# A change to a kernel

A Trainium2 kernel in Tile. Each change is traced through the code before it is run; then its result is given, and at the end why.

## The inputs

From the reference program:

~~~python
D_MODEL = 1024
BATCH = 1
SEQ = 256
DEPTH = 2
HEAD_DIM = 64
N_NSA_HEADS = 8
N_NSA_KV = 2
NSA_GROUP = N_NSA_HEADS // N_NSA_KV
N_FOX_HEADS = 8
MIX_WIDTH = (N_NSA_HEADS + N_FOX_HEADS) * HEAD_DIM
N_BRANCH = 3
CMP_LEN = 32
CMP_STRIDE = 16
CMP_HIDDEN = 256
SEL_BLOCK = 64
SEL_TOPK = 16
WINDOW = 512
Q_BLOCK = 128
SEL_Q_BLOCK = 32
ROPE_THETA = 500000.0
ROPE_DIMS = HEAD_DIM // 4
D_FF = 4 * D_MODEL
NORM_EPS = 1e-6
NEG_INF = -1e30
FORCED_SCORE = 1e4
NSA_Q_COLS = N_NSA_HEADS * HEAD_DIM
KV_COLS = N_NSA_KV * HEAD_DIM
NSA_GATE_COLS = N_NSA_HEADS * N_BRANCH
FOX_COLS = N_FOX_HEADS * HEAD_DIM
FOX_F_COLS = N_FOX_HEADS
COL_SIZES = (NSA_Q_COLS, KV_COLS, KV_COLS, KV_COLS, KV_COLS, KV_COLS, KV_COLS, NSA_GATE_COLS, FOX_COLS, FOX_COLS, FOX_COLS, FOX_F_COLS)
IN_COLS = NSA_Q_COLS + 6 * KV_COLS + NSA_GATE_COLS + 3 * FOX_COLS + FOX_F_COLS
kernel_name = "nsa_fox_hymba_sandwich_trunk"
_drawn_inputs = setup_inputs
def setup_inputs(seed: int = 0) -> dict:
    key = jax.random.key(seed)
    ks = jax.random.split(key, 22)
    f32 = jnp.float32
    nrm = lambda k, shape, fan_in: jax.random.normal(k, shape, f32) * (fan_in ** -0.5)
    small = lambda k, shape, sc: sc * jax.random.normal(k, shape, f32)
    gain = lambda k: 1.0 + 0.05 * jax.random.normal(k, (DEPTH, D_MODEL), f32)
    cmp_in = CMP_LEN * HEAD_DIM
    return {
        "x": jax.random.normal(ks[0], (BATCH, SEQ, D_MODEL), f32),
        "w_in": nrm(ks[1], (DEPTH, D_MODEL, IN_COLS), D_MODEL),
        "b_nsa_gate": small(ks[2], (DEPTH, NSA_GATE_COLS), 0.01),
        "b_forget": jax.random.uniform(ks[3], (DEPTH, N_FOX_HEADS), f32, minval=1.0, maxval=6.0),
        "cmp_pos_k": small(ks[4], (DEPTH, CMP_LEN, HEAD_DIM), 0.1),
        "cmp_w1_k": nrm(ks[5], (DEPTH, cmp_in, CMP_HIDDEN), cmp_in),
        "cmp_b1_k": small(ks[6], (DEPTH, CMP_HIDDEN), 0.01),
        "cmp_w2_k": nrm(ks[7], (DEPTH, CMP_HIDDEN, HEAD_DIM), CMP_HIDDEN),
        "cmp_b2_k": small(ks[8], (DEPTH, HEAD_DIM), 0.01),
        "cmp_pos_v": small(ks[9], (DEPTH, CMP_LEN, HEAD_DIM), 0.1),
        "cmp_w1_v": nrm(ks[10], (DEPTH, cmp_in, CMP_HIDDEN), cmp_in),
        "cmp_b1_v": small(ks[11], (DEPTH, CMP_HIDDEN), 0.01),
        "cmp_w2_v": nrm(ks[12], (DEPTH, CMP_HIDDEN, HEAD_DIM), CMP_HIDDEN),
        "cmp_b2_v": small(ks[13], (DEPTH, HEAD_DIM), 0.01),
        "w_out": nrm(ks[14], (DEPTH, MIX_WIDTH, D_MODEL), MIX_WIDTH),
        "w_up": nrm(ks[15], (DEPTH, D_MODEL, D_FF), D_MODEL),
        "w_down": nrm(ks[16], (DEPTH, D_FF, D_MODEL), D_FF),
        "g_pre_mix": gain(ks[17]),
        "g_post_mix": gain(ks[18]),
        "g_pre_mlp": gain(ks[19]),
        "g_post_mlp": gain(ks[20]),
    }
def setup_inputs(seed=0):
    import zlib
    import numpy as np
    out = dict(_drawn_inputs(seed))
    spreads = {}
    factors = {'b_nsa_gate': 26.762,
     'cmp_pos_k': 6.475,
     'cmp_b1_k': 64.0,
     'cmp_b2_k': 64.0,
     'cmp_b1_v': 8.0,
     'cmp_b2_v': 5.165}
    for name, (base, spread) in spreads.items():
        noise = np.random.default_rng([zlib.crc32(name.encode()), seed]).standard_normal(out[name].shape)
        drawn = base * np.exp(spread * noise) if base else spread * noise
        out[name] = __import__('jax').numpy.asarray(drawn.astype(out[name].dtype))
    for name, factor in factors.items():
        out[name] = (out[name] * factor).astype(out[name].dtype)
    return out
~~~

## The kernel

This version passes the check below. Parts that the changes do not touch are left out, as marked.

~~~python
import collections
import heapq
from contextlib import ExitStack, contextmanager
import numpy as np
import concourse.bass as bass
import concourse.tile as tile
from concourse import mybir
F32 = mybir.dt.float32
F32R = mybir.dt.float32r
AF = mybir.ActivationFunctionType
OP = mybir.AluOpType
PSUM = bass.MemoryType.PSUM
P = 128
D = 1024
S = 256
NT = 2
DEPTH = 2
HD = 64
FF = 4096
NIN = 2848
# ... lines 21 to 31 stand in the diff
NFIRST = 768
UPK = 7
TOK, WBUFS, RBUFS = 6, 7, 9
LOAD_LEAD, SPLIT_LEAD = 12, 1
OPERANDS = ("whi", "wlo", "xT", "act0", "act1", "qT", "kx0", "kx1", "raw", "gain", "tok", "rl",
            "pr", "prT", "x0", "x1", "fV", "cum", "cs", "pcT", "vbig", "vS", "vW", "kstk", "kstv", "rT")
EPS = 1e-6
# ... lines 39 to 41 left out
C_ID, C_ROPE, C_SID, C_TRI, C_MASK, C_CM, C_M01, C_SEL, C_END = np.cumsum(
    [0, 128, 64, 32, 256, 256, 32, 32, 16]).tolist()
def constants():
    c = np.zeros((P, C_END), np.float32)
    i = np.arange(P)
    c[:, C_ID:C_ID + P] = np.eye(P)
    causal = np.where(i[None, :] <= i[:, None], 0.0, NEG)
# ... lines 49 to 51 left out
    inv = np.float32(500000.0) ** (-np.arange(8, dtype=np.float32) * np.float32(2.0) / np.float32(16.0))
    for t in range(NT):
        ang = (i + t * P).astype(np.float32)[:, None] * inv[None, :].astype(np.float32)
        o = C_ROPE + 32 * t
        c[:, o:o + 8] = c[:, o + 8:o + 16] = np.cos(ang)
        c[:, o + 16:o + 24] = -np.sin(ang)
        c[:, o + 24:o + 32] = np.sin(ang)
        ok = (16 * np.arange(16) + 31)[None, :] <= (i + t * P)[:, None]
        c[:, C_CM + 16 * t:C_CM + 16 * t + 16] = np.where(ok, 0.0, NEG)
# ... lines 61 to 66 left out
def _regroup(ix, pattern, sizes):
    def parse(s):
        out, group = [], None
        for tok in s.replace("(", " ( ").replace(")", " ) ").split():
            if tok == "(":
                group = []
            elif tok == ")":
                out.append(group)
                group = None
            elif group is None:
                out.append([tok])
            else:
                group.append(tok)
# ... lines 80 to 82 left out
    for axis, names in zip(ix.shape, left):
        known = [sizes[n] for n in names if n in sizes]
        for n in names:
            dims[n] = sizes[n] if n in sizes else axis // int(np.prod(known))
    flat = [n for names in left for n in names]
    ix = ix.reshape([dims[n] for n in flat])
    ix = ix.transpose([flat.index(n) for names in right for n in names])
    return ix.reshape([int(np.prod([dims[n] for n in names])) for names in right])
class Buf:
    def __init__(self, pool, shape, dtype, name, tag, bufs, psum):
        self.pool, self.shape, self.dtype, self.name, self.tag, self.bufs = pool, shape, dtype, name, tag, bufs
        self.psum, self.real = psum, None
        self.size = int(np.prod(shape[1:]))
        self.writes, self.reads, self.ops = [], [], 0
class View:
    def __init__(self, buf, p, ix, dtype, chain=()):
        self.buf, self.p, self.ix, self.dtype, self.chain = buf, p, ix, dtype, chain
    @property
    def shape(self):
        return [self.p[1] - self.p[0]] + list(self.ix.shape)
    def _with(self, step, p=None, ix=None, dtype=None):
        return View(self.buf, p or self.p, self.ix if ix is None else ix, dtype or self.dtype, self.chain + (step,))
    def __getitem__(self, key):
        key = key if isinstance(key, tuple) else (key,)
        a, b, _ = key[0].indices(self.p[1] - self.p[0])
        return self._with(lambda ap: ap[key], (self.p[0] + a, self.p[0] + b), self.ix[key[1:]])
    def rearrange(self, pattern, **sizes):
        return self._with(lambda ap: ap.rearrange(pattern, **sizes), ix=_regroup(self.ix, pattern, sizes))
    def to_broadcast(self, shape):
        return self._with(lambda ap: ap.to_broadcast(shape), ix=np.broadcast_to(self.ix, shape[1:]))
    def bitcast(self, dtype):
        return self._with(lambda ap: ap.bitcast(dtype), dtype=dtype)
    def mask(self):
        m = np.zeros(self.buf.size, bool)
        m[self.ix.ravel()] = True
# ... lines 118 to 123 left out
class Op:
    __slots__ = ("engine", "name", "args", "kw", "key", "urgent", "cost", "deps", "succs", "bufs",
                 "missing", "ready", "start", "end", "tile", "rank")
class Recorder:
# ... lines 128 to 130 left out
        self.after = None
        for e in ("tensor", "vector", "scalar", "sync"):
            setattr(self, e, _Engine(self, e))
    def tile(self, pool, shape, dtype, name, tag=None, bufs=1, psum=False):
        tag = tag or name
        b = Buf(pool, shape, dtype, name, (id(pool), tag), bufs, psum)
        b.label = tag
        return View(b, (0, shape[0]), np.arange(b.size).reshape(shape[1:]), dtype)
    @contextmanager
    def stretch(self):
# ... lines 141 to 143 left out
        self.add("tensor", "stretch", (parts[0][1][0], parts[0][1][1], parts), {})
    def add(self, engine, name, args, kw):
        if self.group is not None:
            assert engine == "tensor"
            self.group.append((name, args, kw))
            return
        op = Op()
        op.engine, op.name, op.args, op.kw = engine, name, args, kw
        op.key = len(self.ops) if self.key is None else self.key
        if self.lane is not None and self.key is None:
# ... lines 154 to 156 left out
        for _, a, k in args[2] if name == "stretch" else [(name, args, kw)]:
# ... lines 158 to 161 left out
        deps = {} if self.after is None else {self.after: -1e9}
        op.bufs = []
        for is_out, v in sorted(views, key=lambda x: x[0]):
            b, m = v.buf, v.mask()
            if b not in op.bufs:
                op.bufs.append(b)
            def against(entries):
                for o, p, q, bank in entries:
                    if o is not op and o not in deps and (
# ... lines 171 to 175 left out
            if is_out:
# ... lines 177 to 179 left out
                b.writes.append(entry)
            else:
                if b.psum:
                    for o, _, _, _ in b.reads:
                        if o.engine != engine and o is not op and o not in deps:
                            deps[o] = 130.0
                b.reads.append(entry)
        op.deps = deps
        for b in op.bufs:
            if not b.ops:
                self.fifo.setdefault(b.tag, []).append(b)
            b.ops += 1
        op.succs = []
        for d in deps:
            d.succs.append(op)
        self.ops.append(op)
# ... lines 196 to 214 left out
            for b in op.bufs:
                if taker.get(b) in first and first[taker[b]] in due:
                    d = min(d, due[first[taker[b]]] - (260 if b.psum else 150) - cost)
            due[op] = d
        for op in out:
            op.rank = op.key if op.engine == "tensor" else due[op]
# ... lines 221 to 231 stand in the diff
        left = {}
        for op in self.ops:
            op.missing, op.ready, op.start = len(op.deps), 0.0, None
            for b in op.bufs:
                left[b] = b.ops
        waiting = {e: [] for e in ("tensor", "vector", "scalar", "sync")}
        busy = dict.fromkeys(waiting, 0.0)
        bus, tiled = 0.0, (P, P)
        for op in self.ops:
            if not op.missing:
                waiting[op.engine].append(op)
        hot = {e: collections.deque(op for op in self.ops if op.urgent and op.engine == e) for e in waiting}
        def estimate(op, memo):
            if op not in memo:
                memo[op] = max(op.ready, t, busy[op.engine] if op.urgent else 0)
                if op.missing > 6 or not op.urgent or not fits(op):
                    memo[op] = 1e12
                elif op.missing:
                    memo[op] = max([memo[op]] + [estimate(d, memo) + d.cost + lat for d, lat in op.deps.items()
                                                 if d.start is None])
            return memo[op]
        def fits(op):
            taken = {}
            for b in op.bufs:
                if b not in live:
                    n = taken.get(b.tag, 0)
                    if free[b.tag] <= n or self.fifo[b.tag][head[b.tag] + n] is not b:
# ... lines 259 to 264 left out
        while events:
            t, _, released = heapq.heappop(events)
            if released is not None:
# ... lines 268 to 270 left out
            for e, ops in waiting.items():
                while busy[e] <= t:
                    best = None
                    for op in ops:
                        if op.ready <= t and (best is None or (best.urgent, -best.rank) < (op.urgent, -op.rank)) and fits(op):
                            best = op
                    if best is None:
                        break
                    if not best.urgent and e != "tensor" and not force:
                        q = hot[e]
                        while q and q[0].start is not None:
                            q.popleft()
                        memo = {}
                        if any(estimate(op, memo) < t + WAIT * best.cost for op in list(q)[:4] if op.start is None and fits(op)):
                            break
                    ops.remove(best)
                    for b in best.bufs:
                        if b not in live:
                            live.add(b)
                            free[b.tag] -= 1
                            head[b.tag] += 1
                    best.start = t
                    out.append(best)
                    if e == "sync":
                        busy[e] = t + 450
                        bus = max(bus, t + 1150) + best.cost
                        best.end = bus + 900
# ... lines 298 to 305 stand in the diff
                        left[b] -= 1
                        if not left[b]:
                            count += 1
                            heapq.heappush(events, (best.end + (260 if b.psum else 150), count, b.tag))
                    for s in best.succs:
                        s.ready = max(s.ready, t, best.end + s.deps[best])
                        s.missing -= 1
                        if not s.missing:
                            waiting[s.engine].append(s)
# ... lines 315 to 321 left out
    def emit(self):
        with self.tc.manual_schedule():
            for op in self.order():
                for b in op.bufs:
                    b.real = b.real if b.real is not None else b.pool.tile(b.shape, b.dtype, name=b.name, tag=b.label, bufs=b.bufs)
                real = lambda v: v.resolve() if isinstance(v, View) else v
                for name, args, kw in op.args[2] if op.name == "stretch" else [(op.name, op.args, op.kw)]:
                    getattr(getattr(self.nc, op.engine), name)(
                        *[real(v) for v in args], **{k: real(v) for k, v in kw.items()})
class _Engine:
    def __init__(self, rec, engine):
        self.rec, self.engine = rec, engine
    def __getattr__(self, name):
        return lambda *args, **kw: self.rec.add(self.engine, name, args, kw)
def _tile(op):
    up = lambda n: next(m for m in (32, 64, P) if n <= m)
    lhsT = op.args[1]
    return (P, P) if op.name == "transpose" else (up(lhsT.shape[0]), up(int(np.prod(lhsT.shape[1:]))))
def _latency(a, b):
    if a.engine == "sync":
        return 50.0
    if a.engine == b.engine == "tensor":
        return 0.0
    if a.engine == "tensor":
        return 360.0 if b.name == "tensor_tensor_reduce" else 200.0
# ... lines 347 to 352 stand in the diff
    if op.engine == "sync":
        v = views[0][1]
# ... lines 355 to 367 stand in the diff
        if op.name == "tensor_reduce":
            n = int(np.prod(op.args[1].shape[1:]))
        fast = op.name in ("tensor_copy", "tensor_scalar", "memset") and not any(v.buf.psum for _, v in views)
        aps = sum(isinstance(v, View) for v in op.args[2:4]) if op.name == "tensor_scalar" else int(
            op.name == "scalar_tensor_tensor" and isinstance(op.args[2], View))
        return 68 + 64 * aps + n * (0.52 if fast else 1.04) + 10 * (op.name == "tensor_tensor_reduce")
    src = op.args[1]
    aps = sum(isinstance(op.kw.get(k), View) for k in ("bias", "scale", "accum_out"))
    return n / 1.2 + (55 if src.buf.psum else 92) + 93 * aps
class Weights:
# ... lines 378 to 380 left out
    def load(self, i):
        kind, shape, src = self.units[i]
        self.raw[i] = self.tile([P] + shape, F32, name="w1" if kind == "raw" else "wraw", tag="raw", bufs=RBUFS)
        self.nc.sync.dma_start(self.raw[i], src)
    def get(self, i):
        nc, marks = self.nc, self.marks
        assert len(marks) == i
        marks.append(len(nc.ops))
# ... lines 389 to 391 left out
        kind, shape, src = self.units[i]
# ... lines 393 to 397 left out
        hi = self.tile([P] + shape, F32R, name="whi", tag="whi", bufs=WBUFS)
        lo = self.tile([P] + shape, F32R, name="wlo", tag="wlo", bufs=WBUFS)
        for j in range(shape[0]) if i < len(FIRSTS) else [slice(None)]:
# ... lines 401 to 416 left out
def trunk(nc, A, consts_in, out, sbp, pp):
    def tile(shape, dtype, name, tag=None, bufs=1):
        return nc.tile(sbp[(tag or name) not in OPERANDS], shape, dtype, name, tag, bufs)
    def psum(tag):
        return nc.tile(pp, [P, 512], F32, tag, tag, {"acc": 2, "x": 2, "s": 3, "o": 1}[tag], psum=True)
    def small(shape, name, bufs=2):
        return tile(shape, F32, name=name, tag=name, bufs=bufs)
    units, index = [], {}
    def add_unit(key, shape, src, kind="split"):
        index[key] = len(units)
        units.append((kind, shape, src))
# ... lines 428 to 470 left out
    gcol = small([P, 8], "gcol", 1)
    both = tile([P, 2, D], F32, name="first", tag="gain")
    xTk = []
    for k in range(8):
# ... lines 475 to 486 left out
        xTk.append(f[:, o:o + S])
        W.raw[k] = f[:, None, o + S:o + NFIRST]
    nc.after = nc.ops[-1]
# ... lines 490 to 495 left out
    nc.after = None
# ... lines 497 to 501 left out
    one_t = small([P, 1], "one", 1)
# ... lines 503 to 513 left out
    def load_gains(*rows):
        g = tile([P, 2, D], F32, name="gains", tag="gain")
# ... lines 516 to 518 left out
    def load_params(l):
        bias = small([P, 32], "bias")
        nc.sync.dma_start(bias, A["bias"][l].partition_broadcast(P))
        w2t = small([P, 560], "w2", 1)
        nc.sync.dma_start(w2t[:, :550], A["w2"][l])
        w2 = w2t[:, :512].rearrange("p (s c j d) -> p s c j d", s=2, c=2, j=2)
        return w2t[:, 512:550], bias, {"k": w2[:, 0], "v": w2[:, 1]}
    def mm3(ps, a, b, start, stop, check=True):
        for j, (u, v) in enumerate(((0, 0), (0, 1), (1, 0))):
            nc.tensor.matmul(ps, a[u], b[v], start=start and j == 0, stop=stop and j == 2,
                             skip_group_check=not check)
# ... lines 530 to 557 stand in the diff
    half = lambda n: slice(n * 512, n * 512 + 512)
    def to_xT(t, n, xg, xT):
        ps = psum("s")
        for k in range(4):
            nc.tensor.transpose(ps[:, k * P:k * P + P], xg[:, k * P:k * P + P], ident)
        split(ps.rearrange("p (k n) -> p k n", k=4), [y[:, 4 * n:4 * n + 4, t * P:t * P + P] for y in xT[:2]])
    def pre_gain(g_post, g_next):
        xo = []
        for t in range(NT):
            xo.append(tile([P, D], F32, name="xo", tag="qT", bufs=3))
# ... lines 568 to 582 stand in the diff
            nc.scalar.activation(junk, acc[n], AF.Square, scale=1.0 / 32.0, accum_out=sq[:, n:n + 1])
            if pre:
# ... lines 585 to 591 stand in the diff
            xg = []
            for n in range(2):
                xg.append(mg[n])
                for c in (0, 256):
                    a = n * 512 + c
                    nc.vector.scalar_tensor_tensor(xg[n][:, c:c + 256], mg[n][:, c:c + 256], r,
                                                   pre[1][t][:, a:a + 256], op0=OP.mult, op1=OP.add)
            yield
            for n in range(2):
                to_xT(t, n, xg[n], xT)
            yield
        for n in range(2):
            if pre:
                m[n] = times("m", n, g_post)
            nc.vector.scalar_tensor_tensor(X[t][:, half(n)], m[n], r, X[t][:, half(n)],
                                           op0=OP.mult, op1=OP.add)
            if store is not None:
                nc.sync.dma_start(store[:, half(n)], X[t][:, half(n)])
        yield
    def rope(dst, src, t, nh):
# ... lines 612 to 615 left out
        t1 = small([P, 8, 16], "rope1", 1)[:, :nh, :]
        t2 = small([P, 8, 16], "rope2", 1)[:, :nh, :]
# ... lines 618 to 623 left out
    xT = new_xT()
    def first_xT(k):
        hi, lo = (y[:, k, :] for y in xT[:2])
        g = (gcol if k else gcol0)[:, k:k + 1]
        nc.scalar.activation(hi, xTk[k], AF.Copy, scale=g)
        nc.vector.scalar_tensor_tensor(lo, xTk[k], g, hi.bitcast(F32), op0=OP.mult, op1=OP.subtract)
# ... lines 630 to 633 left out
    r_mix = [None, None]
    carry = None
    for l in range(DEPTH):
# ... lines 637 to 641 left out
        par = {} if first else dict(zip(("smT", "bias", "w2"), params))
        kv_tok, kS, kW, q_tok, q_rot = ([None] * 2 for _ in range(5))
        vS, vW, fV, gate = ([None] * 2 for _ in range(4))
        gates = small([P, NT, 24], "gate")
        T = {}
        oT = {}
        accs = {}
        def dup(dst, src, r):
            nc.scalar.activation(dst.rearrange("p (h j d) -> p h j d", j=2, d=HD),
                                 heads(src)[:, :, None, :].to_broadcast([P, src.shape[1] // HD, 2, HD]),
                                 AF.Copy, scale=r)
        def evac0(t, ps):
            r = r_mix[t]
# ... lines 655 to 658 left out
            vS[t] = small([P, 128], "vS")
            nc.vector.tensor_scalar(vS[t], ps[:, 384:512], r, None, op0=OP.mult)
            rope(heads(kS[t]), heads(kS[t]), t, 4)
        def evac1(t, ps):
            r = r_mix[t]
            kW[t] = tile([P, 256], F32, name="kW", tag="kSW", bufs=3)
            dup(kW[t], ps[:, 0:128], r)
            z = small([P, 32], "z")
            nc.vector.scalar_tensor_tensor(z, ps[:, 256:288], r, par["bias"], op0=OP.mult, op1=OP.add)
            vW[t] = small([P, 128], "vW")
            nc.vector.tensor_scalar(vW[t], ps[:, 128:256], r, None, op0=OP.mult)
            zf = z[:, 24:32]
            a = small([P, 8], "absz")
            nc.vector.scalar_tensor_tensor(a, zf, -1.0, zf, op0=OP.mult, op1=OP.max)
            gate[t] = gates[:, t, :]
            nc.scalar.activation(gate[t], z[:, 0:24], AF.Exp, scale=-1.0)
            nc.scalar.activation(a, a, AF.Exp, scale=-1.0)
            nc.scalar.activation(a, a, AF.Ln, bias=one_t)
            m = small([P, 8], "minz")
            nc.vector.tensor_scalar(m, zf, 0.0, -8.0, op0=OP.min, op1=OP.mult)
            rope(heads(kW[t]), heads(kW[t]), t, 4)
            nc.vector.tensor_scalar(gate[t], gate[t], 1.0, None, op0=OP.add)
            nc.vector.reciprocal(gate[t], gate[t])
            a, m = (v[:, None, :].to_broadcast([P, 4, 8]) for v in (a, m))
            nc.vector.scalar_tensor_tensor(lf[t][:, :, 0:8], a, 8.0, m, op0=OP.mult, op1=OP.add)
        def evac2(t, ps):
            q_tok[t] = tokt("q_tok")
            nc.scalar.activation(q_tok[t], ps, AF.Copy, scale=r_mix[t])
# ... lines 687 to 689 left out
            nc.vector.tensor_scalar(q, heads(ps), r_mix[t], None, op0=OP.mult)
# ... lines 691 to 693 left out
        def evac5(t, ps):
            fV[t] = tile([P, 512], F32, name="fV", tag="fV", bufs=2)
            nc.scalar.activation(fV[t], ps, AF.Copy, scale=r_mix[t])
# ... lines 697 to 706 left out
        def k_transpose(br, src):
# ... lines 708 to 711 left out
            split(ps.rearrange("p (g n) -> p g n", g=2), [y[:, :, br, :] for y in kx])
# ... lines 713 to 790 left out
            T["vbig"] = tile([P, 2, P], F32R, name="vbig")
# ... lines 792 to 835 left out
                T["pcT"].append(tile([P, 512], F32R, name="pcT", tag="tok", bufs=TOK))
# ... lines 837 to 885 left out
        def in_chunk_T(c, name):
            begin = len(nc.ops)
            ps = [psum("acc") for _ in range(2)]
            for q, (k0, k1) in enumerate(parts_of(l, c)):
                w = weight(l, "in", c, q)
                for k in range(k0, k1):
                    for b in range(4):
                        mm3(ps[b // 2][:, (b % 2) * S:(b % 2) * S + S], [y[:, k - k0, b * P:b * P + P] for y in w],
                            [y[:, k, :] for y in xT[:2]], k == 0 and b % 2 == 0, k == 7, check=False)
# ... lines 895 to 906 left out
        def row_scales():
            ps = psum("s")
            for t in range(NT):
                nc.tensor.matmul(ps[:, t * P:t * P + P], r_mix[t].to_broadcast([P, P]), ident, start=t == 0, stop=t == 1,
                                 skip_group_check=True)
            T["r"] = small([P, S], "rT", 1)
            nc.scalar.activation(T["r"], ps[:, :S], AF.Copy)
        def out_k(k, ts=(0, 1), w=None):
            hi, lo = w or weight(l, "out", k)
            kind = "nsa" if k < 4 else "fox"
            for t in ts:
                for n in range(2):
                    if k == 0:
                        accs[t, n] = psum("x" if t == 0 else "acc")
                    mm3(accs[t, n], [oT[kind, j][:, k % 4, t * P:t * P + P] for j in range(2)],
                        (hi[:, 0, half(n)], lo[:, 0, half(n)]), k == 0, k == 7)
                    yield
        done = set()
        def stream():
            def part(name, gen):
                yield from gen
                done.add(name)
# ... lines 929 to 938 left out
        def step():
            lane, nc.lane = nc.lane, None
            r = next(st_gen, "end")
            nc.lane = lane
            return r
        def fill(n):
            for _ in range(n):
                if step() in ("wait", "end"):
                    return
        def fill_to(name):
            while name not in done:
                assert step() not in ("wait", "end")
        def fox_scores(pair):
            ps = [psum("s") for _ in range(2)]
            rows = [slice(par * HD, par * HD + HD) for par in range(2)]
            with nc.stretch():
                for o, n, q0 in ((0, 128, 0), (128, 256, 128)):
                    for par, h in enumerate(rows):
                        nc.tensor.matmul(ps[par][:, o:o + n], T["fqT"][h, pair, q0:q0 + P], T["fkT"][h, pair, 0:n],
                                         start=o == 0, stop=False, skip_group_check=True)
                for par, h in enumerate(rows):
                    i = 2 * pair + par
                    nc.tensor.matmul(ps[par][:, 0:384], selr[h, i:i + 1].to_broadcast([HD, P]), T["cum"][h],
                                     start=False, stop=True, skip_group_check=True)
            return [(x[:, 0:128], x[:, 128:384]) for x in ps]
        def nsa_scores(e):
            pair, par = e[1:3]
            g = pair // 2
            q = T["qS"][:, 2 * pair + par, :]
# ... lines 968 to 972 left out
            return [(ps[0][:, br * P:br * P + P], ps[1][:, br * S:br * S + S]) for br in range(2)]
        def scores(e):
            kind, pair, par, br = e[:4]
            if kind == "fox":
                if par == 0:
                    T["sc"] = fox_scores(pair)
                ps = T["sc"][par]
            else:
                if br == 1:
                    T["sc"] = nsa_scores(e)
                ps = T["sc"][br - 1]
            p = small([P, 384], "pr", 3)
            st = small([P, 4], "st", 4)
            for a, b, t in SEGS:
                nc.vector.tensor_tensor_reduce(
                    out=p[:, a:b], in0=ps[t], in1=cst[:, C_MASK + 256 - (b - a):C_MASK + 256], op0=OP.add, op1=OP.min,
                    scale=-0.125, scalar=3.0e38, accum_out=st[:, t:t + 1])
            for a, b, t in SEGS:
                nc.scalar.activation(p[:, a:b], p[:, a:b], AF.Exp, scale=-1.0, bias=st[:, t:t + 1],
                                     accum_out=st[:, 2 + t:3 + t])
            return p, st
        def scale(e, p, st):
            kind, pair, par, br = e[:4]
            nc.vector.reciprocal(st[:, 2:4], st[:, 2:4])
            for a, b, t in SEGS:
                if kind == "fox":
                    nc.vector.tensor_scalar(p[:, a:b], p[:, a:b], st[:, 2 + t:3 + t], None, op0=OP.mult)
                else:
                    c = 3 * (2 * pair + par) + br
                    nc.vector.tensor_scalar(p[:, a:b], p[:, a:b], st[:, 2 + t:3 + t], gate[t][:, c:c + 1],
                                            op0=OP.mult, op1=OP.mult)
        def probs_T(p, eng, e):
# ... lines 1005 to 1007 left out
            kind, pair, par, br = e
            if kind == "nsa" and pair % 2:
                if br == 1:
                    T["prX"] = tile([P, 4, S], F32, name="prX", tag=f"act{par}", bufs=2).rearrange("p b n -> p (b n)")
                pT = T["prX"][:, (br - 1) * 384:br * 384]
            else:
                pT = small([P, 384], "prT", 6)
            if eng:
                nc.scalar.activation(pT, ps[:, :384], AF.Copy)
# ... lines 1017 to 1023 stand in the diff
                        for kb in range(2):
                            for par in range(2):
                                h = slice(par * HD, par * HD + HD)
# ... lines 1027 to 1036 stand in the diff
                for j in range(2):
                    oT[kind, j] = tile([P, 4, S], F32R, name="oT", tag=f"act{j}", bufs=2)
            split(o.rearrange("p (b n) -> p b n", b=2), [oT[kind, j][:, pair - 1:pair + 1, :] for j in range(2)])
            for x in (pair - 1, pair):
                done.add(("o", x + (0 if kind == "nsa" else 4)))
        if first:
            for n, _ in enumerate(in_chunk(0, evac0)):
                if n == 11:
                    nc.after = nc.ops[-1]
                    par.update(zip(("smT", "bias", "w2"), load_params(0)))
# ... lines 1047 to 1060 stand in the diff
            nc.scalar.activation(ident_r, ident, AF.Copy)
        fill(4)
        kx = [tile([P, 2, 2, S], F32R, name="kx", tag=f"kx{j}") for j in range(2)]
        k_transpose(0, kS)
        fill(4)
        gather_blocks(0)
        fill_to("c1")
# ... lines 1068 to 1073 left out
        T["qS"] = tile([P, 8, S], F32R, name="qS", tag="gain")
# ... lines 1075 to 1096 left out
        flat = [("nsa", pair, par, br) for pair in range(4) for par in range(2) for br in (1, 2)]
        flat += [("fox", pair, par, 0) for pair in range(4) for par in range(2)]
        side = {0: compressed_scores, 1: compressed_exp, 2: compressed_scale, 3: compressed_T,
# ... lines 1100 to 1105 left out
        for i in range(len(flat) + 4):
            if 0 <= i - 1 < len(flat):
                scale(flat[i - 1], *st[i - 1])
            if i < len(flat):
                st[i] = scores(flat[i])
                if i == 15:
                    done.add("nsa")
                    g_post, g_pre2 = load_gains(("g_post_mix", l), ("g_pre_mlp", l))
            fill(1)
            if i in side:
                side[i]()
                fill(1)
            if 0 <= i - 2 < len(flat):
                pTs[flat[i - 2]] = probs_T(st.pop(i - 2)[0], i % 2, flat[i - 2])
            fill(1)
            j = i - 3
            if 0 <= j < len(flat) and flat[j][2] == 1 and flat[j][3] != 1:
# ... lines 1123 to 1134 stand in the diff
        nc.lane = None
        for k in range(LASTK):
            fill_to(("out", k))
        pre = pre_gain(g_post, g_pre2)
        wl = [weight(l, "out", k) for k in range(LASTK, 8)]
        xT = new_xT()
        def out_last(t, n):
            for k in range(LASTK, 8):
                hi, lo = wl[k - LASTK]
                mm3(accs[t, n], [oT["fox", j][:, k % 4, t * P:t * P + P] for j in range(2)],
                    (hi[:, 0, half(n)], lo[:, 0, half(n)]), False, k == 7)
# ... lines 1146 to 1149 left out
        steps = [sandwich(t, [accs[t, 0], accs[t, 1]], g_post, pre, xT) for t in range(NT)]
        out_last(0, 0)
        out_last(0, 1)
        urgent(steps[0])
        out_last(1, 0)
        urgent(steps[0])
        out_last(1, 1)
        urgent(steps[1])
        last_l = l == DEPTH - 1
# ... lines 1159 to 1173 stand in the diff
                hi, lo = weight(l, "up", fc, b)
                ps = psum("s")
                for k in range(8):
                    nc.tensor.matmul(ps, hi[:, k, :], xT[2][:, k].rearrange("p j n -> p (j n)"), start=k == 0, stop=False,
                                     skip_group_check=True)
                for k in range(8):
                    nc.tensor.matmul(ps[:, S:], lo[:, k, :], xT[0][:, k, :], start=False, stop=k == 7,
                                     skip_group_check=True)
                if then is not None and b == 1:
# ... lines 1183 to 1188 left out
                if b % 2:
                    rl = small([P, 512], "rl")
# ... lines 1191 to 1196 left out
        def up0():
# ... lines 1198 to 1200 left out
            def products(t, ps, k0, k1):
                for k in range(k0, k1):
                    if ws[k // 2] is None:
                        ws[k // 2] = weight(l, "up", 0, k // 2)
                    w = ws[k // 2]
                    mm3(ps, [y[:, k, t * P:t * P + P] for y in xT[:2]], [y[:, k % 2, :] for y in w], k == 0, k == 7)
            def square(t, ps):
                rl = small([P, 512], "rl")
                nc.scalar.activation(rl, ps, AF.Relu)
                h2[t] = tokt("h2")
                nc.vector.scalar_tensor_tensor(h2[t], ps, 0.0, rl, op0=OP.max, op1=OP.mult)
# ... lines 1212 to 1218 left out
            urgent(steps[1])
            products(0, ps0, UPK, 8)
            square(0, ps0)
            next(steps[0])
            next(steps[1])
# ... lines 1224 to 1229 left out
        ys = {}
        act, then = up0()
        for fc in range(8):
# ... lines 1233 to 1237 left out
            def down(t, n, k, w):
                if fc == 0 and k == 0:
                    ys[t, n] = psum("x" if t == 0 else "acc")
                mm3(ys[t, n], [act[j][:, k, t * P:t * P + P] for j in range(2)],
                    (w[0][:, 0, half(n)], w[1][:, 0, half(n)]), fc == 0 and k == 0, fc == 7 and k == 3)
# ... lines 1243 to 1246 left out
                        for n in range(2):
                            down(t, n, k, w)
                act = nxt
                continue
            pre = None
            if not last_l:
# ... lines 1253 to 1259 stand in the diff
                    for k in range(4):
                        if ws[k] is None:
                            ws[k] = weight(l, "dn", fc, k)
                        down(t, n, k, ws[k])
                    if t == 1 and n == 0 and not last_l:
                        urgent(steps[0])
                        next(steps[0])
                urgent(steps[t])
            carry = None if last_l else steps[1]
_BIG = ["x", "w_in", "cmp_w1_k", "cmp_w1_v", "w_out", "w_up", "w_down",
        "g_pre_mix", "g_post_mix", "g_pre_mlp", "g_post_mlp"]
def layouts(a):
    r = {k: np.ascontiguousarray(a[k]) for k in _BIG}
    w = r["w_in"]
    r["w_in"] = np.concatenate([w[:, :, :1304], w[:, :, 2840:], w[:, :, 1304:2840]], axis=2)
    rows_of = lambda w: w.reshape(DEPTH, -1, P, w.shape[2]).transpose(0, 2, 1, 3).reshape(DEPTH, P, -1)
    w = r["w_in"]
    r["w_in"] = np.concatenate([rows_of(w[:, :, a:b]) for a, b in CHUNKS], axis=2)
# ... lines 1278 to 1282 left out
    rows = np.concatenate([a["cmp_pos_k"].reshape(DEPTH, 16, P), a["cmp_pos_v"].reshape(DEPTH, 16, P),
                           a["cmp_b1_k"].reshape(DEPTH, 2, P), a["cmp_b1_v"].reshape(DEPTH, 2, P),
                           np.concatenate([a["cmp_b2_k"]] * 2 + [a["cmp_b2_v"]] * 2, axis=1).reshape(DEPTH, 2, P)], axis=1)
    r["bias"] = np.concatenate([a["b_nsa_gate"], a["b_forget"]], axis=1)
    w2 = [a[k].reshape(DEPTH, 2, P, 1, HD).transpose(0, 2, 1, 3, 4) for k in ("cmp_w2_k", "cmp_w2_v")]
    w2 = np.stack([np.concatenate([x, x], axis=3) for x in w2], axis=2)
    r["w2"] = np.concatenate([w2.reshape(DEPTH, P, 512), rows.transpose(0, 2, 1)], axis=2)
    xt = a["x"][0].T.reshape(8, P, S).transpose(1, 0, 2).reshape(P, 8 * S)
    f = np.concatenate([xt.reshape(P, 8, S), w[0, :, 512:1024].reshape(8, P, 512).transpose(1, 0, 2)], axis=2)
    r["first"] = np.concatenate([a["g_pre_mix"][0].reshape(8, P).T, f.reshape(P, 8 * NFIRST)], axis=1)
    r["consts"] = constants()
    return {k: np.ascontiguousarray(v) for k, v in r.items()}
def kernel(**inputs):
# ... lines 1296 to 1299 left out
    for name, a in layouts({k: np.asarray(v) for k, v in inputs.items()}).items():
        arrays[f"in_{name}_dram"] = a
        aps[name] = nc.dram_tensor(f"in_{name}_dram", a.shape, F32, kind="ExternalInput").ap()
# ... lines 1303 to 1307 left out
~~~

## The check

Each version is built for the chip and then run in the instruction-level simulator with its race detector on. The run must end, and the outputs must be finite and agree with the reference within bounds. A version can fail by a data race, a semaphore race, a deadlock, NaN or inf, wrong values, a read of memory that it has not written, or a refusal by the build. The simulator fills memory that was never written with NaN and refuses most reads of bytes that still belong to an earlier tile. Tile gives a tile its slot at its first write; tiles of one tag take their slots in the order in which the code first writes them, while other ready work may be reordered; a deadlock over slots is found when the kernel is built.

## Change 1, to the kernel above

~~~diff
--- before.py
+++ after.py
@@ -21,11 +21,11 @@
 NEG = -1e30
 LASTK = 4
 LANE = 0.9
-PASSES = 1
+PASSES = 4
 LANDING = 2500.0
 WAIT = 0.7
 WARM = 4
-RETILE = 145
+ENTER, LEAVE = 90, 200
 SEQ = [(2, 0), (2, 1), (2, 2), (2, 3), (3, 0), (3, 1), (3, 2), (3, 3)]
 EVKEY = 1
 FIRSTS = [(k, k + 1) for k in range(8)]
@@ -221,11 +221,15 @@
     def order(self):
         for op in self.ops:
             op.rank = op.key
-        out = self.schedule()
+        out = best = self.schedule()
+        least = max(op.end for op in out)
         for _ in range(PASSES):
             self.deadlines(out)
             out = self.schedule()
-        return out
+            ends = max(op.end for op in out)
+            if ends < least:
+                best, least = out, ends
+        return best
     def schedule(self):
         free = {tag: q[0].bufs for tag, q in self.fifo.items()}
         head = {tag: 0 for tag in self.fifo}
@@ -298,8 +302,8 @@
                     else:
                         busy[e] = best.end = t + best.cost
                         if e == "tensor" and best.tile != tiled:
+                            busy[e] = best.end = best.end + (tiled == (P, P)) * ENTER + (tiled != (P, P)) * LEAVE
                             tiled = best.tile
-                            busy[e] = best.end = best.end + RETILE
                     count += 1
                     heapq.heappush(events, (busy[e], count, None))
                     for b in best.bufs:
@@ -347,6 +351,14 @@
     if b.engine == "tensor":
         return 260.0 if a.engine == "vector" else 230.0
     return 130.0 if a.engine == "vector" else 145.0
+def _product(name, args, side):
+    n = int(np.prod(args[0].shape[1:]))
+    rounded = args[1].dtype == F32R
+    if name == "transpose":
+        return 85.0 if rounded else 109.0
+    if side > 1:
+        return n / 2.4 + 20 if rounded else n / 0.6 + (60 if n >= 256 else 11)
+    return max(118.0, n / 2.4 + (14 if n > 256 else 13)) if rounded else max(220.0, n / 0.6 + 7)
 def _cost(op, views):
     out = op.args[0] if op.args else op.kw["out"]
     n = int(np.prod(out.shape[1:]))
@@ -355,13 +367,9 @@
         return v.shape[0] * int(np.prod(v.shape[1:])) * 4 / 360.0
     if op.engine == "tensor":
         if op.name == "stretch":
-            return sum(x[1][0].ix.size / (2.4 if x[1][1].dtype == F32R else 0.6) + 20
-                       for x in op.args[2]) / (P // min(op.tile))
-        if op.name == "transpose":
-            return 56.0 if op.args[1].dtype == F32R else 107.0
-        if op.args[1].dtype == F32R:
-            return max(107.0, 3 + n / 2.4)
-        return max(214.0, n / 0.6)
+            side = P // min(op.tile)
+            return sum(_product(*x[:2], side) for x in op.args[2][::side])
+        return _product(op.name, op.args, 1)
     if op.engine == "vector":
         if op.name == "reciprocal":
             return 60 + 6.5 * n
@@ -530,28 +538,23 @@
     def split(src, dst):
         nc.scalar.activation(dst[0], src, AF.Copy)
         nc.vector.tensor_sub(dst[1], src, dst[0].bitcast(F32))
-    def rsqrt_sum(a, b, factor=None):
-        w = small([P, 6], "rsqrt", 6)
-        c, d, h, y, t, r = (w[:, i:i + 1] for i in range(6))
-        f = 1.0 if factor is None else factor
-        nc.vector.tensor_scalar(c, a, f, EPS, op0=OP.mult, op1=OP.add)
+    def rsqrt_sum(a, b, eps=EPS):
+        w = small([P, 5], "rsqrt", 6)
+        c, d, y, t, r = (w[:, i:i + 1] for i in range(5))
+        nc.vector.tensor_scalar(c, a, eps, None, op0=OP.add)
         nc.vector.tensor_scalar(d, c, -0.5, None, op0=OP.mult)
-        if factor is None:
-            h = -0.5
-        else:
-            nc.vector.tensor_scalar(h, factor, -0.5, None, op0=OP.mult)
-        nc.scalar.activation(y, b, AF.Ln, bias=c, scale=f)
+        nc.scalar.activation(y, b, AF.Ln, bias=c)
         nc.scalar.activation(y, y, AF.Exp, scale=-0.5)
-        nc.vector.tensor_scalar(t, b, h, d, op0=OP.mult, op1=OP.add)
+        nc.vector.tensor_scalar(t, b, -0.5, d, op0=OP.mult, op1=OP.add)
         nc.vector.scalar_tensor_tensor(t, y, t, y, op0=OP.mult, op1=OP.mult)
         nc.vector.scalar_tensor_tensor(r, t, 1.5, y, op0=OP.add, op1=OP.mult)
         return r
-    def rstd_of_x(t, tag):
+    def squares_of_x(t, tag):
         ssq = small([P, 2], tag + "s")
         for n in range(2):
             junk = small([P, 512], "rl")
             nc.scalar.activation(junk, X[t][:, half(n)], AF.Square, scale=1.0 / 32.0, accum_out=ssq[:, n:n + 1])
-        return rsqrt_sum(ssq[:, 0:1], ssq[:, 1:2])
+        return ssq[:, 0:1], ssq[:, 1:2]
     def new_xT():
         both = tile([P, 8, 2, S], F32R, name="xT", bufs=1)
         return [both[:, :, j, :] for j in range(2)] + [both]
@@ -568,15 +571,12 @@
             nc.vector.tensor_mul(xo[t], X[t], g_next)
         nc.vector.tensor_mul(g_next, g_next, g_post)
         return g_next, xo
-    def sandwich(t, acc, g_post, pre=None, xT=None, r4=None, r2=None, store=None):
+    def sandwich(t, acc, g_post, pre=None, xT=None, eps=EPS, store=None):
         sq = small([P, 2], "sq")
         m, mg = [None, None], [None, None]
         def times(name, n, gain):
             y = tokt(name)
-            if r2 is None:
-                nc.vector.tensor_mul(y, acc[n], gain[:, half(n)])
-            else:
-                nc.vector.scalar_tensor_tensor(y, acc[n], r2, gain[:, half(n)], op0=OP.mult, op1=OP.mult)
+            nc.vector.tensor_mul(y, acc[n], gain[:, half(n)])
             return y
         for n in range(2):
             junk = small([P, 512], "rl")
@@ -585,7 +585,7 @@
                 mg[n] = times("mg", n, pre[0])
             if n == 0 and not pre:
                 m[0] = times("m", 0, g_post)
-        r = rsqrt_sum(sq[:, 0:1], sq[:, 1:2], r4)
+        r = rsqrt_sum(sq[:, 0:1], sq[:, 1:2], eps)
         if not pre:
             m[1] = times("m", 1, g_post)
         if pre:
@@ -1017,7 +1017,7 @@
             else:
                 nc.vector.tensor_copy(pT, ps[:, :384])
             return pT
-        def pv(o, pairs, last):
+        def pv(o, pairs, alone):
             with nc.stretch():
                 for q, terms in enumerate(pairs):
                     for i, (pT, V, cols) in enumerate(terms):
@@ -1027,10 +1027,10 @@
                                 c = cols[par]
                                 if kb == 0:
                                     nc.tensor.matmul(o[h, q * S:q * S + S], V[0][:, c:c + HD], pT[par][:, 0:S],
-                                                     start=q == 0 and i == 0, stop=False, skip_group_check=True)
+                                                     start=alone and q == 0 and i == 0, stop=False, skip_group_check=True)
                                 else:
                                     nc.tensor.matmul(o[h, q * S + P:q * S + S], V[1][:, c:c + HD], pT[par][:, S:S + P],
-                                                     start=False, stop=last and i == len(terms) - 1,
+                                                     start=False, stop=i == len(terms) - 1,
                                                      skip_group_check=True)
         def o_evac(o, kind, pair):
             if (kind, 0) not in oT:
@@ -1047,14 +1047,14 @@
                     nc.sync.dma_start(cst[:, C_TRI:], consts_in[:, C_TRI:])
                     nc.after = None
                     for t in range(NT):
-                        r_mix[t] = rstd_of_x(t, "rm")
+                        r_mix[t] = rsqrt_sum(*squares_of_x(t, "rm"))
         else:
             for n, _ in enumerate(in_chunk(0, evac0, by_token=True)):
                 if n == 6:
                     urgent(carry)
                     next(carry)
                     for t in range(NT):
-                        r_mix[t] = rstd_of_x(t, "rm")
+                        r_mix[t] = rsqrt_sum(*squares_of_x(t, "rm"))
         row_scales()
         if first:
             nc.scalar.activation(selr, cst[:, C_SEL:C_SEL + 8], AF.Copy)
@@ -1123,12 +1123,12 @@
                 kind, pair, par, br = flat[j]
                 if pair % 2:
                     o = psum("o")
+                    if br:
+                        nc.tensor.matmul(o, T["vbig"][:, pair // 2], T["pcT"][pair // 2], start=True, stop=False,
+                                         skip_group_check=True)
                     cols = lambda q: [(q // 2) * HD] * 2 if br else [2 * q * HD, 2 * q * HD + HD]
                     pv(o, [[([pTs.pop((kind, q, x, b)) for x in range(2)], (fV, vS, vW)[b], cols(q))
                             for b in ((1, 2) if br else (0,))] for q in (pair - 1, pair)], not br)
-                    if br:
-                        nc.tensor.matmul(o, T["vbig"][:, pair // 2], T["pcT"][pair // 2], start=False, stop=True,
-                                         skip_group_check=True)
                     o_evac(o, kind, pair)
             if i >= 12 or i % 2:
                 fill(1)
@@ -1159,15 +1159,14 @@
         g_post2, gpre = load_gains(("g_post_mlp", l), *([] if last_l else [("g_pre_mix", l + 1)]))
         if not last_l:
             params = load_params(l + 1)
-        r2s, r4s = [], []
+        epss = []
         def row_factors():
             for t in range(NT):
-                r = rstd_of_x(t, "rp")
-                for tag, rs in (("r2", r2s), ("r4", r4s)):
-                    x = small([P, 1], tag, 4)
-                    nc.vector.tensor_mul(x, r, r)
-                    rs.append(x)
-                    r = x
+                a, b = squares_of_x(t, "rp")
+                x = small([P, 2], "epsr", 4)
+                nc.vector.scalar_tensor_tensor(x[:, 0:1], a, EPS, b, op0=OP.add, op1=OP.add)
+                nc.vector.scalar_tensor_tensor(x[:, 1:2], x[:, 0:1], EPS, x[:, 0:1], op0=OP.mult, op1=OP.mult)
+                epss.append(x[:, 1:2])
         def up(fc, then=None):
             a = [tile([P, 4, S], F32R, name="aT", tag=f"act{j}", bufs=2) for j in range(2)]
             for b in range(4):
@@ -1253,7 +1252,7 @@
                 xT = new_xT()
                 pre = pre_gain(g_post2, gpre)
             ws = [None] * 4
-            steps = [sandwich(t, [ys[t, 0], ys[t, 1]], g_post2, pre, xT, r4s[t], r2s[t],
+            steps = [sandwich(t, [ys[t, 0], ys[t, 1]], g_post2, pre, xT, epss[t],
                               out[0].rearrange("(t p) d -> t p d", p=P)[t] if last_l else None) for t in range(NT)]
             for t in range(NT):
                 for n in range(2):
~~~

### Trace

1. Hunks in diff order.
 - Constants: PASSES goes from 1 to 4; RETILE is replaced by ENTER and LEAVE.
 - `order`: keeps the schedule with the smallest end time.
 - `schedule`: the retile charge becomes 90 or 200.
 - `_product` and `_cost`: new estimates of tensor durations.
 - `rsqrt_sum`: tag `rsqrt` shrinks from [P,6] to [P,5], and `factor` becomes an additive `eps`.
 - `rstd_of_x` becomes `squares_of_x` (tags `rms`, `rps`, `rl`).
 - `sandwich`: loses r4 and r2, gains `eps`.
 - `pv`: the start and stop flags change on bank `o`.
 - r_mix: two call sites are rewritten.
 - The vbig/pcT product moves ahead of `pv`.
 - `row_factors`: new tag `epsr`, [P,2], 4 buffers, in place of `r2` and `r4`.
 - The MLP `sandwich` call passes `epss[t]`.

2. `order`. Can returning an older schedule emit an inconsistent program? `schedule` rebuilds `free`, `head`, `left`, `missing`, `ready` and `start` on each call, and it appends to `out`. `emit` reads only the order of the list, plus `b.real`, which is set during emission. `op.end` and `op.rank` are overwritten by later passes, but `least` was taken right after its own pass, and `ends` likewise. `best` refers to the list, so rebinding `out` does not change it. The body of `deadlines` is mostly left out; its printed tail sets only `op.rank`. Any returned list came from one simulated run in which `fits` granted slots in fifo order and every op was appended after its dependencies. It is therefore one global order that every engine queue can follow.

3. Retile charge. `(tiled == (P, P)) * ENTER + (tiled != (P, P)) * LEAVE` is evaluated before `tiled = best.tile`, so it looks at the old tile. It affects simulated time and, through it, the order in which ops are picked and emitted. Semaphores come from Tile and not from these numbers, so a poor estimate costs speed and nothing else.

4. `_product`. For a stretch, `op.args[2]` holds `(name, args, kw)` triples, so `*x[:2], side` yields name, args, side. In `pv`, out is [64,256] for kb=0 and [64,128] for kb=1 and lhsT is [128,64], so `_tile` gives (128,64) and side is 2; `[::2]` takes every other product. In `fox_scores` K is 64, so side is 2 again. Every printed matmul and transpose passes out and lhsT positionally, so `args[0].shape` and `args[1].dtype` exist. The function returns a float on all branches.

5. `rsqrt_sum`. c = a+eps, d = -0.5c, y = exp(-0.5·ln(b+c)), t = -0.5b+d = -0.5(a+b+eps), then t·y², then (t+1.5)·y. This is one Newton step on rsqrt(a+b+eps), as in the old unscaled form. Five columns are unpacked from `range(5)`, and c, d, y, t, r are each written before they are read. `eps` may be a float or a [P,1] view in the scalar position; the Trainium skill's Vector engine page allows a per-partition [P,1] operand there, and `d` already stands in such a position. Both r_mix calls unpack a pair into (a, b), with eps defaulting to EPS.

6. MLP scaling. Is the removed r² factor restored somewhere? The up path takes unnormalised X times gain, and squared ReLU makes the true result r²·acc. Its norm is r²·acc·rsqrt(r⁴·mean(acc²)+eps). Dividing through by r² gives acc·rsqrt(mean(acc²)+eps/r⁴). With r⁻² = ms+eps, the needed term is eps·(ms+eps)². The code forms x0 = (a+EPS)+b = ms+eps, then x1 = (x0·EPS)·x0. The two agree exactly in algebra, with `scale=1.0/32.0` squared giving 1/1024 in both means. In `sandwich`, mg and m now hold acc·gain without r², and r is the new factor, so both `mg*r + xo` and `m*r + X` are right. For the mix sandwich, eps stays EPS and r2 was None before, so its values do not move.

7. Arguments. The MLP call is `sandwich(t, [...], g_post2, pre, xT, epss[t], store)`; the signature is `(t, acc, g_post, pre, xT, eps, store)`. The positions match. The mix call passes five arguments. `epss[t]` is indexed where `r4s[t]` was, so `row_factors` must already have run in both versions. Its call site is left out, and the list is still appended once per t.

8. Lifetime of `epsr`. Each layer makes two tiles, read last by that layer's MLP `tensor_scalar`. Four slots hold both layers without reuse. Both columns are written, and column 1 reads column 0 through recorded views, so Tile orders the pair. The `rsqrt` tag now has fewer tiles: r_mix 2, mix 2, MLP 2 per layer, the same six slots, with layer 1's r_mix reusing layer 0's r_mix slots long after their last read. Space: `rsqrt` does not grow, and `epsr` takes 4 slots in place of the 8 of `r2` plus `r4`.

9. Bank `o`, NSA. Run pair 1: j = 7, i = 10. The vbig matmul has lhsT [128,128] and out [128,512] with start=True. By the Trainium skill's PSUM page, that clears the written bits of the whole bank over all four quadrants, and the matmul then sets them on every column it writes, which is all 512. Then `alone = not br` is False for br = 2, so every `pv` matmul has start False and adds. For q=0, i=0, kb=0 the output is o[h,0:256]; kb=1 adds on o[h,128:256]; q=1 adds on 256:512. No second start reaches the bank, so the vbig sum survives.

10. Bank `o`, fox. br = 0, so alone is True. Start is set at q=0, i=0, kb=0 for par 0 (quadrants 0–1) and par 1 (quadrants 2–3): separate zero regions. kb=1 adds on columns whose bits are set. At q=1, columns 256:512 have clear bits, so kb=0 overwrites and kb=1 adds. The sequence of starts equals the old one.

11. Stop flags. NSA now stops at i == 1 for each q, and then q=1 continues after q=0's stop. The PSUM page says the last flag behaves as 0x0, and the fox path already stops per q in this way, with `skip_group_check=True` on all of them.

12. Is pcT written before the moved read? `T["pcT"]` is appended by a side step; the old read lay in this same iteration, only after `pv`. `T["pcT"][pair // 2]` was recorded earlier in either case, and the dependency comes from the view. The `o` tag has one slot. Taken earlier by the vbig product, it waits only on `pv` and the evacuation behind it, whose inputs (prT, prX, V) do not need a later `o`. No cycle forms, and `fits` simulates the same hold. Tensor writes to `o` run in program order across full and column tiles that share all 128 rows, so the row-tile collision does not arise.

13. Weighing. Every value change is algebraically equal to the old form, operands are legal, and space does not grow. The riskiest access is the accumulation onto the vbig product, closed by `start=alone and q == 0 and i == 0` with alone False on NSA. Remaining doubt lies in left-out lines that might name a removed identifier. The forecast is a pass.

Verdict before the run: it passes the check (chance of passing: 92 in 100).

### Result

The version passed the check.

## Why change 1 passed

A near version produced NaN or inf:

~~~text
NonfiniteError: dt.float32@z_3694_set:[[32, 128], [1, 24]]_acted has 528 nonfinite elements, 17.1875%
~~~

From that version to this one (the hunks that bear on the fault; 8 others are left out):

~~~diff
--- before.py
+++ after.py
@@ -536,5 +544,6 @@
         nc.vector.tensor_scalar(c, a, eps, None, op0=OP.add)
         nc.vector.tensor_scalar(d, c, -0.5, None, op0=OP.mult)
-        nc.vector.tensor_scalar(y, b, c, None, op0=OP.add)
+        nc.scalar.activation(y, b, AF.Ln, bias=c)
+        nc.scalar.activation(y, y, AF.Exp, scale=-0.5)
         nc.vector.tensor_scalar(t, b, -0.5, d, op0=OP.mult, op1=OP.add)
         nc.vector.scalar_tensor_tensor(t, y, t, y, op0=OP.mult, op1=OP.mult)
~~~

The rule comes from the code. In `rsqrt_sum`, the last two vector lines are one Newton step, r = y(1.5 − 0.5·s·y²) with s = a+b+eps, and that step needs y already near s^(−1/2). The lines that supply it are `nc.scalar.activation(y, b, AF.Ln, bias=c)` followed by `nc.scalar.activation(y, y, AF.Exp, scale=-0.5)`. The change rewrites the first, dropping `scale=f`, and keeps the second.

The near version has `nc.vector.tensor_scalar(y, b, c, None, op0=OP.add)` instead, so y = s and r = s(1.5 − 0.5·s³). At s near 1 this is still close to 1, but at s = 4 it is 4·(1.5 − 32) = −122. The sandwiches scale their additions to `X` by this r, and `r_mix` comes from the same function. `evac1` forms z as `ps·r + bias` and takes `AF.Exp` with `scale=-1.0` of `z[:, 0:24]`, the [128, 24] access in the message. An element of z below about −88 overflows to inf there; 528 of 3072 elements are nonfinite. Likely this is layer 1, since the drawn `x` has mean square near 1; the message names no layer.

The scaling is also kept: `epss` holds EPS·(ms+EPS)², which replaces the removed `r2` and `r4` exactly in algebra.

On a chip. No chip run of this version is shown, and a pass in the simulator leaves that open.

The trace in hindsight. The forecast was right. Step 5 decided it: it derived y = (b+c)^(−1/2) and the Newton step from it, the very lines on which the near version differs. Step 6 closed the other value change, and steps 9 and 10 closed the moved start on bank `o`. 

Step 2 rested partly on the left-out body of `deadlines`, step 7 on the unseen call of `row_factors`, and step 12 on the left-out lines around the append to `pcT`. The pass settles for the simulator that these raise no fault and that no left-out line uses a removed name, the doubt left open in step 13.

To carry over. When a reciprocal square root routine ending in a Newton step is rewritten, check that its seed is still an approximation of the inverse root for every magnitude its callers pass, since a seed equal to the sum works only near 1.
